# A change to a kernel

A Trainium2 kernel in raw Bass. Each change is traced through the code before it is run; then its result is given, and at the end why.

## The inputs

From the reference program:

~~~python
D_MODEL = 1024
BATCH = 1
SEQ = 256
DEPTH = 2
N_A_LAYERS = DEPTH // 2
N_B_LAYERS = DEPTH - N_A_LAYERS
CHUNK = 128
GMLP_WIDTH = 2 * D_MODEL
GMLP_GROUPS = 16
GMLP_GROUP_DIM = GMLP_WIDTH // GMLP_GROUPS
N_HEADS = 16
HEAD_DIM = D_MODEL // N_HEADS
Q_BLOCK = 128
FFN_HIDDEN = -(-8 * D_MODEL // (3 * 256)) * 256
EPS = 1e-6
CHUNK_2 = 64
HEAD_DIM_2 = 64
ROPE_THETA = 10000.0
D_FF = 2816
DSA_Q_BLOCK = 32
A_HEADS = D_MODEL // (4 * HEAD_DIM_2)
A_VDIM = 2 * HEAD_DIM_2
B_HEADS = D_MODEL // (2 * HEAD_DIM_2)
IDX_HEADS = 8
IDX_DIM = 32
TOPK_MAX = 256
C_HEADS = D_MODEL // HEAD_DIM_2
C_LEFT_CHUNKS = 8
MAX_REL = 256
REL_TABLE = MAX_REL + CHUNK_2
MIX_WIDTH = A_HEADS * A_VDIM + B_HEADS * HEAD_DIM_2
EVEN_SIZES = (2 * A_HEADS * HEAD_DIM_2, 2 * A_HEADS * HEAD_DIM_2, A_HEADS * A_VDIM,
              B_HEADS * HEAD_DIM_2, B_HEADS * HEAD_DIM_2, B_HEADS * HEAD_DIM_2,
              IDX_HEADS * IDX_DIM, IDX_DIM, IDX_HEADS)
EVEN_PROJ = sum(EVEN_SIZES)
def setup_inputs(seed=0):
    out = dict(first_inputs(seed))
    for name, value in second_inputs(seed + 1).items():
        if name != "x":
            out[name + "_2"] = value
    return out
def setup_inputs(seed=0):
    import zlib
    import numpy as np
    out = dict(_drawn_inputs(seed))
    spreads = {}
    factors = {'a_b_in': 5.176,
     'a_ln_g': 4.747,
     'a_ln_b': 52.954,
     'kv_ada_b': 2.995,
     'k_norm_g': 4.038,
     'b_q_norm_g': 3.518,
     'even_subln_2': 60.931,
     'odd_rel_bias_2': 5.204,
     'norm_g_2': 2.816}
    for name, (base, spread) in spreads.items():
        noise = np.random.default_rng([zlib.crc32(name.encode()), seed]).standard_normal(out[name].shape)
        drawn = base * np.exp(spread * noise) if base else spread * noise
        out[name] = __import__('jax').numpy.asarray(drawn.astype(out[name].dtype))
    for name, factor in factors.items():
        out[name] = (out[name] * factor).astype(out[name].dtype)
    return out
~~~

## The kernel

This version passes the check below. Parts that the changes do not touch are left out, as marked.

~~~python
from contextlib import ExitStack
import numpy as np
import concourse.bass as bass
from concourse import mybir
F32 = mybir.dt.float32
F32R = mybir.dt.float32r
ALU = mybir.AluOpType
ACT = mybir.ActivationFunctionType
AX_X = mybir.AxisListType.X
D = 1024
T = 256
F = 2816
# ... lines 13 to 70 left out
    out, at = [], 0
# ... lines 72 to 113 left out
COL, NCOL = {}, 0
# ... lines 115 to 119 left out
CST, NCST = {}, 0
# ... lines 121 to 160 left out
class Signal:
    def __init__(self, sem):
        self.sem, self.n, self.at = sem, 0, {}
# ... lines 164 to 171 left out
class Queue:
    def __init__(self, e):
        self.e, self.counting, self.seen = e, isinstance(e, Tally), {}
    def wait_ge(self, signal, key):
        v = signal.value(key, self.counting)
        if v > self.seen.get(id(signal), 0):
            self.seen[id(signal)] = v
            self.e.wait_ge(signal.sem, v)
    def then_inc(self, ins, signal, key):
        signal.n += 1
        signal.at[key] = signal.n
        ins.then_inc(signal.sem, 1)
class Ring:
    def __init__(self, bufs):
        self.bufs, self.turn, self.place, self.ends, self.before = bufs, 0, {}, {}, {}
# ... lines 187 to 190 left out
        before = self.before[key] = self.ends.get(i)
# ... lines 192 to 199 left out
def build(nc, c_d, w_d, col_d, cst_d, x_d, row_d, bs_d, ws_d, rel_d, out_d):
    ctx = ExitStack()
    with ctx:
        signals = []
        def signal(name):
            signals.append(Signal(ctx.enter_context(nc.semaphore("s_" + name))))
            return signals[-1]
# ... lines 207 to 210 left out
        at = [0]
# ... lines 212 to 235 left out
        cst = sb("cst", [128, CST["tri"][0]])
        col = sb("col", [128, NCOL])
# ... lines 238 to 255 left out
        xT = place("xT", [128, 8, T], F32, side)
# ... lines 257 to 270 left out
        dL = place("dL", [128, T], F32, big + 33792)
        lf = [place(f"lf{i}", [128, T], F32, big + 34816 + 1024 * i) for i in range(3)]
        dR = place("dR", [128, 4, T], F32, big + 38912)
        aq = place("aq", [128, 4, T], F32, big)
        ak = place("ak", [128, 4, T], F32, big + 4096)
        av = place("av", [128, 2, 512], F32, big + 8192)
        bq = place("bq", [128, 4, T], F32, big + 12288)
        bk = place("bk", [128, 4, T], F32, big + 16384)
        bv = place("bv", [128, 2, 512], F32, big + 20480)
        ix = place("ix", [128, 3, T], F32, big + 24576)
        iw = place("iw", [128, 2, 8], F32, big + 27648)
        sc = place("sc", [128, 2, T], F32, big + 28672)
        sel = place("sel", [128, 2, T], F32, big + 30720)
        rl = Ring([place(f"rl{i}", [128, 512], F32, big + 32768 + 2048 * i) for i in range(3)])
        oa = place("oa", [128, 4, T], F32, big + 38912)
        top8 = place("top8", [128, 2, 8], F32, big + 43008)
        oq = place("oq", [128, 8, T], F32, big)
        ok = place("ok", [128, 8, T], F32, big + 8192)
        ov = place("ov", [128, 2, 1024], F32, big + 16384)
        bT = place("bT", [128, 16, T], F32, big + 24576)
        turned = cact[:, 0:2 * T].rearrange("p (n t) -> p n t", n=2)
        rope_tab = {"cos32": Sb.bufs[0][:, :], "sin32": Sb.bufs[1][:, :], "cos64": turned[:, 0, :], "sin64": turned[:, 1, :]}
        def C(name):
            o, w = CST[name]
            return cst[:, o:o + w]
        def colat(name, i=0):
            return col[:, COL[name] + i:COL[name] + i + 1]
        def pcols(name, i):
            return col[:, COL[name] + 8 * i:COL[name] + 8 * i + 8]
        def modcols(sec):
            return mod[:, 8 * sec:8 * sec + 8]
        def bc4(ap, n=4):
            return ap.unsqueeze(1).to_broadcast([128, n, ap.shape[-1]])
        def along(columns):
            return columns.unsqueeze(2).to_broadcast([128, columns.shape[-1], 128])
        def tokens(buf):
            return buf[:, :, :].rearrange("p a t -> p (a t)")
        def tokens2(buf):
            return buf[:, :, :].rearrange("p (a b) t -> p a (b t)", a=2)
        PRE = {"a_out": ("pre_ffn_g", 0, 4, 3), "dn0": ("kv_norm_g", 0, 13, 12), "q": ("pre_mix_g", 1, 7, 6),
               "o": ("pre_ffn_g", 1, 10, 9)}
        DER = {key: n for n, key in enumerate(["first", "a_out", "dn0", "q", "o"] + [("row", n) for n in ("a_out", "dn0", "o", "dn1")])}
        def inputs_of(name):
            if name in PRE:
                return der[:, DER[name], :], modcols(PRE[name][3])
            return pcols("norm_g", PLAIN[name]), None
        PLAIN = {"dn1": 0, "dn2": 2, "even_out": 4, "dn3": 6, "dn4": 8, "odd_out": 10}
        STAT, OVER = {"y": 0, "x": 4}, {"y": 8, "x": 9}
        RY, RX = OVER["y"], OVER["x"]
        def sums(name, m, o):
            return ss[:, list(NORMS).index(name), m, o:o + 1]
        def cmask(name, qb):
            return C(name)[:, 128:256] if qb == 0 else C(name)
        ident = C("ident")
        bst = small[:, 0:48].rearrange("p (a g s) -> p a g s", a=2, g=4)
        mv = small[:, 48:52].rearrange("p (a s) -> p a s", a=2)
        rstd = small[:, 52:54]
        less_mean = small[:, 54:56]
        prod = small[0:64, 56:58]
        el = small[:, 58:60]
        nlam = small[:, 60:61]
        sub8 = small[:, 61:62]
        qg = small[:, 62:63]
        pst = [ctx.enter_context(nc.psum_tensor(f"pp{i}", [128, 2, 512], F32)) for i in range(4)]
        bank = [pst[i // 2][:, i % 2, :] for i in range(8)]
        class Pair:
            def __init__(self, i):
                self.tiles = pst[i][:, :, :].rearrange("p b (m t) -> p (b m) t", t=T)
                self.rows = pst[i][:, :, :]
        pairs = Ring([Pair(0), Pair(1), Pair(2)])
        fillp = Ring([Pair(0)])
        misc = Ring([bank[6], bank[7]])
        s_r, t_r, o_r = Ring([bank[2], bank[3]]), Ring([bank[4], bank[5]]), Ring([bank[6], bank[7]])
        rings = [ta, tb, Sb, Pb, PT, rl, pairs, fillp, misc, s_r, t_r, o_r]
        every, _ = stream()
        items = [it for it in every if it[0] != "rows"]
        row_off = {it[6]: it[1] for it in every if it[0] == "rows"}
        pieces = [i for i, it in enumerate(items) if it[0] == "mm"]
        order = {i: j for j, i in enumerate(pieces)}
        of_group = {}
        for j, i in enumerate(pieces):
            of_group.setdefault(items[i][6], []).append(j)
        s_raw = [signal(f"raw{i}_landed") for i in range(NRAW)]
        s_ld = {n: signal(n + "_landed") for n in ("c", "col", "xT", "x", "cst", "ws", "bin", "bs", "rel")}
        s_gain = signal("gain_landed")
        s_out = signal("out_stored")
        s_set = signal("constants_set")
        s_wh, s_wl, s_ada = signal("weight_hi"), signal("weight_lo"), signal("ada_taken")
        s_mm, s_stat, s_aux = signal("weights_multiplied"), signal("squares_summed"), signal("side_matmuls")
        s_sc, s_tr, s_pv = signal("scores"), signal("turned"), signal("values")
        s_hi, s_lo = signal("x_hi"), signal("x_lo")
        s_cact, s_sq, s_root, s_bias = signal("cact"), signal("squares"), signal("root"), signal("half_sums")
        s_gate, s_sideact = signal("gate"), signal("side_act")
        s_exp, s_pt = signal("exp"), signal("turned_copied")
        s_rs, s_mod, s_x, s_y = signal("rs"), signal("mod"), signal("x_new"), signal("y_scaled")
        s_prod, s_side = signal("product"), signal("side_dve")
        s_red, s_nrm = signal("negated_max"), signal("normalised")
        LAST = {}
        for name, gi in of_group:
            LAST[name] = max(gi, LAST.get(name, 0))
        def last_mm(name):
            return (name, LAST[name], "end")
        H_FREE = {3: "kv_v", 4: "gate1", 8: "bqk", 12: "ov"}
        def units(kind):
            out = []
            if kind == "even":
                for h in range(4):
                    for qb in range(2):
                        subs = [(aq[r, h, 128 * qb:128 * qb + 128], ak[r, h, 0:128 * (qb + 1)])
                                for r in (slice(0, 64), slice(64, 128))]
                        out.append(dict(u=len(out), h=h, tile=h, qb=qb, nk=128 * (qb + 1), rows=slice(0, 128), subs=subs,
                                        kind="a", last=qb == 1, first=qb == 0))
            qq, kk, heads = {"fox": (qT, kT, 16), "even": (bq, bk, 8), "odd": (oq, ok, 16)}[kind]
            t0 = len(out) // 2
            for h in range(heads):
                for qb in range(2):
                    r = slice(64 * (h % 2), 64 * (h % 2) + 64)
                    nk = 128 * (qb + 1)
                    out.append(dict(u=len(out), h=h, tile=t0 + h // 2, qb=qb, nk=nk, rows=r,
                                    subs=[(qq[r, h // 2, 128 * qb:128 * qb + 128], kk[r, h // 2, 0:nk])],
                                    kind={"fox": "f", "even": "b", "odd": "o"}[kind],
                                    last=h % 2 == 1 and qb == 1, first=h % 2 == 0 and qb == 0))
            return out
        class Fill:
            def __init__(self, steps):
                self.steps, self.done = steps, set()
            def step(self):
                said = next(self.steps, "end")
                if said == "end":
                    return False
                if said:
                    self.done.add(said)
                return True
            def until(self, name):
                while name not in self.done:
                    assert self.step(), name
            def finish(self):
                while self.step():
                    pass
        def st_row(kind, u, s):
            n = u["u"] if kind != "even" else 2 * u["u"] + s if u["u"] < 8 else 8 + u["u"]
            return n + {"fox": 0, "even": 32, "odd": 0}[kind]
        def attend(us, stages, fill, rate, needs, later, nibble=lambda: None):
            for i in range(len(us) + 5):
                for g in later[:]:
                    if next(g, "end") == "end":
                        later.remove(g)
                for lag, name in ((4, "turn"), (5, "values"), (2, "normalise"), (1, "exps"), (0, "scores")):
                    if 0 <= i - lag < len(us):
                        u = us[i - lag]
                        for at_u, at_lag, what in needs:
                            if u["u"] >= at_u and lag == at_lag:
                                fill.until(what)
                        if name in stages:
                            stages[name](u)
                for _ in range(rate(i)):
                    nibble()
                    if not fill.step():
                        break
                nibble()
            for g in later[:]:
                for _ in g:
                    pass
            later.clear()
        FOX_NEEDS = [(16, 0, "second"), (16, 5, "own")]
        EVEN_NEEDS = [(8, 0, "b")]
        ODD_NEEDS = [(16, 0, "second"), (16, 5, "own")]
# ... lines 438 to 450 left out
        def tensor_program(e):
# ... lines 452 to 664 left out
            def head_norm(key, ring=misc):
                q.wait_ge(s_sq, (key, 1))
                q.wait_ge(s_ld["cst"], 0)
# ... lines 668 to 907 left out
            head("dn4", "ov", 0, (s_sideact, ("v", "ov0", 1)))
            rs_row("dn4")
            whole("oq", 0, h(11), (s_side, ("oq", 0)))
            whole("ok", 0, h(11), (s_side, ("ok", 0)))
            cross(None, (pairs, misc))
            fill = Fill(odd_fill())
            for _ in range(4):
                fill.step()
            attention("odd", units("odd"), fill, odd_rate, ODD_NEEDS,
                      lambda u: ((lambda kb: ov[:, kb, 64 * u["h"]:64 * u["h"] + 64]), [(s_sideact, ("v", "ov%d" % (u["u"] // 16), 1))]),
                      lambda u: [(s_side, ("oq", u["u"] // 16)), (s_side, ("ok", u["u"] // 16))])
            end_attention("odd")
            fill.finish()
            pairs.ends[0] = fillp.ends.pop(0, pairs.ends[0])
            row_begin("odd_out", 1, (s_y, ("odd_out", 1, 1)))
            tail("odd_out", h(12))
            ffn(5, "odd_out")
            for c in range(2):
                turning("dn5", 1, c)()
        class Ahead:
            def __init__(self, make):
                self.make, self.item, self.part, self.used = make, 0, 0, 0
            def upto(self, j):
                while self.item <= pieces[min(j, len(pieces) - 1)] and self.item < len(items):
                    self.rest()
            def rest(self):
                if self.part:
                    while self.part:
                        self.quarter()
                else:
                    self.make(self.item, 0, 1)
                    self.item += 1
            def quarter(self):
                i = self.item
                if items[i][0] == "ada":
                    self.make(i, 0, 1)
                    self.item += 1
                    return
                self.make(i, self.part, 4)
                self.part = (self.part + 1) % 4
                self.item += self.part == 0
            def nibble(self):
                i = self.item
                if i < len(items) and (items[i][0] == "ada" or order[i] - NW < self.used):
                    self.quarter()
            def group(self, name, gi, between=None, ahead=NW, upto=None):
                for n, j in enumerate(of_group[(name, gi)][:upto]):
                    if between and n == 1:
                        between()
                    self.upto(j + (ahead if n == 0 else NW) - 1)
                    self.used = j + 1
            def tail(self, name):
                self.upto(of_group[(name, 1)][-1] + 2)
            def steps(self, name, gi, mode):
                js = of_group[(name, gi)]
                for j in js:
                    self.upto(j)
                    kt, n = items[pieces[j]][4:6]
                    for _ in range(kt if j != js[-1] else n // 128 if mode == "T" else 2):
                        yield
                    self.used = j + 1
        def taken(i):
            return (s_mm, ("piece", order[i])) if items[i][0] == "mm" else (s_ada, i)
        def scalar_program(e):
            q = Queue(e)
            def make(i, part, parts):
                if items[i][0] == "ada":
                    return
                j, (kt, n) = order[i], items[i][4:6]
                w = kt * n // parts
                c = slice(part * w, part * w + w)
                q.wait_ge(s_raw[i % NRAW], i // NRAW)
                if j >= NW:
                    q.wait_ge(s_mm, ("piece", j - NW))
                q.then_inc(e.activation(wh[j % NW][:, c], raw[i % NRAW][:, c], ACT.Copy), s_wh, (j, part))
                s_wh.at[j] = s_wh.n
            ahead = Ahead(make)
            def root_tables():
                q.wait_ge(s_set, "eps")
                e.activation(warm[:, :], eps[0:1, :], ACT.Sqrt)
# ... lines 988 to 994 stand in the diff
                q.wait_ge(s_stat, ("x0", 7))
                b = misc.of(("stat", "x0"))
                q.then_inc(e.activation(root[:, :], b[:, 0:T], ACT.Sqrt, bias=eps[:, 0:1], scale=1.0 / D), s_root, "x0")
            def first_h(tiles):
                for m in tiles:
                    s = tb.of(("h", 0, m - m % 2))
                    q.wait_ge(s_y, ("h", 0, m))
                    q.then_inc(e.activation(hh[:, m, :], s[:, m % 4, :], ACT.Identity, bias=modcols(0)[:, m:m + 1]), s_hi, ("h", 0, m, 1))
                    s_hi.at["h", 0, m, 0] = s_hi.n
            def half_square(key, src, m, half):
                name, which = key
                o = STAT[which] + half
                q.then_inc(e.activation(junk[half][:, :], src, ACT.Square, accum_out=sums(name, m, o)), s_sq, (*key, m, half))
            def half_bias(key, m):
                name, which = key
                halved = which == "y" and NORMS[name]["halve"]
                q.wait_ge(s_set, "eps")
                q.wait_ge(s_sq, (*key, m, 0))
                o = STAT[which]
                q.then_inc(e.activation(sums(name, m, o + 2), sums(name, m, o), ACT.Identity, bias=(eps4 if halved else eps)[:, 0:1],
                                        scale=(4.0 if halved else 1.0) / D), s_bias, (*key, m))
            def root_of(key, m):
                name, which = key
                halved = which == "y" and NORMS[name]["halve"]
                o = STAT[which]
                q.wait_ge(s_bias, (*key, m))
                q.wait_ge(s_sq, (*key, m, 1))
                q.then_inc(e.activation(sums(name, m, o + 3), sums(name, m, o + 1), ACT.Sqrt, bias=sums(name, m, o + 2),
                                        scale=(4.0 if halved else 1.0) / D), s_root, (*key, m))
            def y_square(name, g, m):
                q.wait_ge(s_mm, (name, g, m))
                half_square((name, "y"), bank_of(name, g, m), m, g)
            def y_first(name):
                for m in range(2):
                    y_square(name, 0, m)
                    half_bias((name, "y"), m)
            def hi_of(hv, m, c):
                if hv == 3:
                    q.wait_ge(s_mm, (H_FREE[3], 1, m))
                    src = h3[:, m, 4 * c:4 * c + 4, :]
                else:
                    src = hf[:, 4 * c:4 * c + 4, :]
                q.wait_ge(*hf_done(hv, m, c))
                q.then_inc(e.activation(hh[:, 4 * c:4 * c + 4, 128 * m:128 * m + 128], src, ACT.Copy), s_hi, ("h", hv, 4 * c, m))
                for k in range(4 * c, 4 * c + 4):
                    s_hi.at["h", hv, k, m] = s_hi.n
            def shifted(name, hv, m):
                q.wait_ge(s_aux, ("hT", hv, m, 1))
                acols, shift = inputs_of(name)
                q.wait_ge(s_side, ("der", name))
                if hf_taken[0]:
                    q.wait_ge(*hf_taken[0])
                b = misc.of(("hT", hv, m, 1))
                for i in range(4):
                    k = 4 + i
                    ins = e.activation(hf[:, k, :], b[:, 128 * i:128 * i + 128], ACT.Identity, bias=shift[:, k:k + 1], scale=acols[:, k:k + 1])
                q.then_inc(ins, s_sideact, ("hf", hv, m, 1))
                hf_taken[0] = (s_lo, ("h", hv, 7, m))
            hf_taken = [None]
            def boundary(name):
                hv = NORMS[name]["hv"]
                for m in range(2):
                    y_square(name, 1, m)
                    root_of((name, "y"), m)
                    if hv is not None:
                        for c in range(2):
                            q.wait_ge(s_x, (name, m, c))
                            half_square((name, "x"), x[:, m, 512 * c:512 * c + 512], m, c)
                            if c == 0:
                                half_bias((name, "x"), m)
                        root_of((name, "x"), m)
                        if NORMS[name]["early"]:
                            shifted(name, hv, m)
                        for c in range(2):
                            hi_of(hv, m, c)
                    else:
                        q.wait_ge(s_aux, ("hT", 14, m, 1))
                        q.then_inc(e.activation(out_t[:, 4:8, 128 * m:128 * m + 128],
                                                misc.of(("hT", 14, m, 1))[:, :].rearrange("p (c t) -> p c t", c=4), ACT.Copy),
                                   s_sideact, ("out", m))
# ... lines 1075 to 1251 left out
            q.wait_ge(s_ld["c"], 0)
# ... lines 1253 to 1275 left out
            def gelu_u(g):
# ... lines 1277 to 1280 left out
                q.wait_ge(s_ld["col"], 0)
# ... lines 1282 to 1379 left out
        def vector_program(e):
# ... lines 1381 to 1385 left out
            def make(i, part, parts):
                r = raw[i % NRAW]
                if items[i][0] == "ada":
# ... lines 1389 to 1396 left out
                    q.wait_ge(s_ld["col"], 0)
                    o = mod[:, 2 * c:2 * c + 2]
                    q.then_inc(tt(o, o, col[:, COL["ada_b"] + 2 * c:COL["ada_b"] + 2 * c + 2], ALU.add), s_mod, ("mod", c))
# ... lines 1400 to 1408 left out
            def scaled(key, gains, sec, add_one):
                q.wait_ge(s_mod, ("sec", sec))
                q.wait_ge(s_ld["col"], 0)
                q.then_inc(stt(der[:, DER[key], :], modcols(sec), 1.0 if add_one else 0.0, gains, ALU.add, ALU.mult),
                           s_side, ("der", key))
            def first_h_of(j, acols, ready):
# ... lines 1415 to 1419 left out
                for m in (2 * j, 2 * j + 1):
                    o = s[:, m % 4, :]
                    q.then_inc(stt(o, xT[:, m, :], acols[:, m:m + 1], rsx[:, :], ALU.mult, ALU.mult), s_y, ("h", 0, m))
# ... lines 1423 to 1511 left out
            def diagonal(name, gains, sec):
# ... lines 1513 to 1516 left out
                q.wait_ge(s_ld["cst"], 0)
# ... lines 1518 to 1770 left out
            def spatial_bias(g):
                q.wait_ge(s_ld["bs"], 0)
# ... lines 1773 to 1779 left out
            q.wait_ge(s_ld["bin"], 0)
# ... lines 1781 to 1797 left out
            q.wait_ge(s_ld["ws"], 0)
            q.wait_ge(s_ld["cst"], 0)
# ... lines 1800 to 1831 left out
            q.wait_ge(s_ld["x"], 0)
# ... lines 1833 to 1869 left out
            diagonal("o", pcols("post_mix_g", 1), 8)
            fill = Fill(fox_fill())
            attention("fox", units("fox"), fill, fox_rate, FOX_NEEDS, lambda u: (cmask("causal", u["qb"]), []), split_fox)
            fill.finish()
            lp = col[0:64, COL["lam"]:COL["lam"] + 4].rearrange("p (a b) -> p a b", b=2)
            q.then_inc(tt(prod, lp[:, :, 0], lp[:, :, 1], ALU.mult), s_side, "prod")
            q.then_inc(e.tensor_scalar(sub8, colat("subln"), 1.0 - LAMBDA_INIT, None, ALU.mult), s_side, "sub8")
            q.wait_ge(s_sideact, "lam")
            q.then_inc(stt(nlam, el[:, 1:2], LAMBDA_INIT, el[:, 0:1], ALU.subtract, ALU.subtract), s_side, "nlam")
            y_first("o")
            ahead.tail("o")
            boundary("o")
            ffn(1, "o", pcols("post_ffn_g", 1), 11)
            boundary("dn1")
            ffn(2, "dn1")
            boundary("dn2")
            rs_diagonal("dn2")
            ahead.group("av", 0)
            rs_row("dn2")
            q.wait_ge(s_side, ("rs", "dn2"))
            for name in ("cos32", "sin32", "cos64", "sin64"):
                q.then_inc(tt(rope_tab[name], C(name), rsx[:, :], ALU.mult), s_side, ("tab", name))
            ahead.group("idx", 0)
            def idx_rest():
                rope("idx", 0, "32", 3, ix[:, :, :], 1.0)
                q.wait_ge(s_aux, "iw")
                for n in range(2):
                    q.then_inc(e.tensor_scalar(iw[:, n, :], misc.of("iw")[:, 128 * n:128 * n + 8], sums("dn2", n, RX), 0.0625,
                                               ALU.mult, ALU.mult), s_side, ("iw", n))
            ahead.group("aqk", 0, between=idx_rest)
            ahead.group("aqk", 1, between=lambda: rope("aqk", 0, "64", 4, aq[:, :, :], 0.125))
            t_acc = ("iw", 1)
            for qb in (1, 0):
                nk = 128 * (qb + 1)
                o = sc[:, qb, 0:nk]
                for j in range(8):
                    q.wait_ge(s_sideact, ("rl", qb, j))
                    q.wait_ge(s_side, t_acc)
                    r = rl.of(("rl", qb, j))[:, 0:nk]
                    if j == 0:
                        ins = e.tensor_scalar(o, r, iw[:, qb, 0:1], None, ALU.mult)
                    else:
                        ins = stt(o, r, iw[:, qb, j:j + 1], o, ALU.mult, ALU.add)
                    t_acc = ("sc", qb, j)
                    q.then_inc(ins, s_side, t_acc)
                q.wait_ge(s_side, t_acc)
                t_acc = ("sc", qb)
                q.then_inc(tt(o, o, cmask("chunk", qb), ALU.add), s_side, t_acc)
            ahead.group("bv", 0, between=lambda: rope("aqk", 1, "64", 4, ak[:, :, :], 1.0))
            fill = Fill(even_fill())
            attention("even", units("even"), fill, even_rate, EVEN_NEEDS,
                      lambda u: (cmask("chunk", u["qb"]), []) if u["kind"] == "a" else (sel[:, u["qb"], 0:u["nk"]], [(s_side, ("sel", 1))]),
                      split_even)
            fill.finish()
            y_first("even_out")
            ahead.tail("even_out")
            boundary("even_out")
            ffn(3, "even_out")
            boundary("dn3")
            ffn(4, "dn3")
            boundary("dn4")
            rs_diagonal("dn4")
            ahead.group("ov", 0)
            rs_row("dn4")
            q.wait_ge(s_side, ("rs", "dn4"))
            ahead.group("oq", 0)
            odd_q(0, pairs)
            ahead.group("ok", 0)
            odd_k(0, pairs)
            fill = Fill(odd_fill())
            for _ in range(4):
                fill.step()
            attention("odd", units("odd"), fill, odd_rate, ODD_NEEDS,
                      lambda u: (bT[:, u["h"], 256 - u["nk"]:256], [(s_ld["rel"], 0)]), split_odd)
            fill.finish()
            y_first("odd_out")
            ahead.tail("odd_out")
            boundary("odd_out")
            ffn(5, "odd_out")
            boundary("dn5")
# ... lines 1950 to 1957 stand in the diff
                src = w_d[off:off + 128 * kt * n].rearrange("(p f) -> p f", p=128)
                e.dma_start(raw[i % NRAW][:, 0:kt * n], src).then_inc(s_raw[i % NRAW].sem, 16)
            ov_d = out_d.rearrange("(k p) t -> p k t", p=128)
            for m in range(2):
                t = slice(128 * m, 128 * m + 128)
                q.wait_ge(s_y, ("hf", 14, m, 0))
                e.dma_start(ov_d[:, 0:4, t], out_t[:, 0:4, t]).then_inc(s_out.sem, 16)
                q.wait_ge(s_sideact, ("out", m))
                e.dma_start(ov_d[:, 4:8, t], out_t[:, 4:8, t]).then_inc(s_out.sem, 16)
            q.wait_ge(s_out, "all")
        def pool_program(e):
            q = Queue(e)
            q.then_inc(e.memset(ones, 1.0), s_set, "ones")
            e.memset(eps4[:, :], 4.0 * EPS)
            q.then_inc(e.memset(eps[:, :], EPS), s_set, "eps")
            q.wait_ge(s_raw[NRAW - 1], 0)
            o = CST["tri"][0]
            e.dma_start(cst[:, :], cst_d[:, 0:o]).then_inc(s_ld["cst"].sem, 16)
            e.dma_start(tri[:, :], cst_d[:, o:o + 128]).then_inc(s_ld["cst"].sem, 16)
            e.dma_start(wsT[:, :, :], ws_d.rearrange("s (g t) -> s g t", g=16)).then_inc(s_ld["ws"].sem, 16)
            e.dma_start(binr[:, :], row_d.partition_broadcast(128)).then_inc(s_ld["bin"].sem, 16)
            e.dma_start(bsb[:, :, :].rearrange("p g t -> p (g t)"), bs_d.partition_broadcast(128)).then_inc(s_ld["bs"].sem, 16)
            e.dma_start(x[:, :, :].rearrange("p m f -> p (m f)"),
                        w_d[row_off["x"]:row_off["x"] + 256 * D].rearrange("(p f) -> p f", p=128)).then_inc(s_ld["x"].sem, 16)
            def gain_row(name, before):
                q.wait_ge(s_y, (before, 1, 1))
                l, i = NORMS[name]["row"]
                o = row_off["gains", l] + D * i
                e.dma_start(gain[:, :], w_d[o:o + D].partition_broadcast(128)).then_inc(s_gain.sem, 16)
            gain_row("dn2", "dn1")
            gain_row("even_out", "dn2")
            gain_row("dn3", "even_out")
            gain_row("dn4", "dn3")
            gain_row("odd_out", "dn4")
            q.wait_ge(s_mm, last_mm("dn4"))
            e.dma_start(bT[:, :, :], rel_d).then_inc(s_ld["rel"].sem, 16)
            gain_row("dn5", "odd_out")
        for slot, s in enumerate(s_raw):
            s.at = {n: 16 * (n + 1) for n in range(len(items) // NRAW + 1)}
# ... lines 1997 to 2002 stand in the diff
            program(Tally())
        for ring in rings:
            ring.restart()
        for s in signals:
            s.n = 0
        block = ctx.enter_context(nc.Block())
        @block.tensor
        def _(e):
            tensor_program(e)
        @block.scalar
        def _(e):
            scalar_program(e)
        @block.vector
        def _(e):
            vector_program(e)
        @block.gpsimd
        def _(e):
            pool_program(e)
        @block.sync
        def _(e):
            sync_program(e)
def pack_stream(inputs):
    items, total = stream()
    out = np.empty((total,), np.float32)
    for kind, off, parts, k0, kt, n, tag in items:
        blocks = []
        for src, lead, g in parts:
            a = inputs[src]
            for i in lead:
                a = a[i]
            a = a[128 * k0:128 * (k0 + kt)]
            for p in g:
                if p[0] == "zero":
                    blocks.append(np.zeros((128 * kt, p[1]), np.float32))
                else:
                    blocks.append(a[:, p[1]:p[2]])
        w = blocks[0] if len(blocks) == 1 else np.concatenate(blocks, axis=1)
        if kind == "ada":
            w = w.reshape(1024, 2, 128).transpose(2, 1, 0)
        else:
            w = w.reshape(kt, 128, n).transpose(1, 0, 2)
        out[off:off + 128 * kt * n] = w.reshape(-1)
    return out
def pack_columns(inputs):
    def c(a):
        return np.asarray(a).reshape(-1, 128).T
    f16 = inputs["kv_b_f"]
    lam = inputs["even_lambda_2"][0].T
    made = {
        "ada_b": c(inputs["ada_b"]), "kv_ada_b": c(inputs["kv_ada_b"]),
        "pre_mix_g": c(inputs["pre_mix_g"]), "post_mix_g": c(inputs["post_mix_g"]),
        "pre_ffn_g": c(inputs["pre_ffn_g"]), "post_ffn_g": c(inputs["post_ffn_g"]),
        "kv_norm_g": c(inputs["kv_norm_g"]), "a_b_u": c(inputs["a_b_in"][0, :2048]),
        "a_ln_g": c(inputs["a_ln_g"]), "a_ln_b": c(inputs["a_ln_b"]), "norm_g": c(inputs["norm_g_2"]),
        "subln": c(inputs["even_subln_2"]), "q_norm": c(np.tile(inputs["b_q_norm_g"][0], 2)),
        "k_norm": c(np.tile(inputs["k_norm_g"], 2)), "b_f": c(np.tile(f16, 8)),
        "lam": np.concatenate([lam, np.zeros((64, 4), np.float32)], axis=0),
    }
    return np.ascontiguousarray(np.concatenate([made[n] for n, _ in COLS], axis=1))
def lay_out_bias(rel):
    q, k = np.arange(128)[:, None] + 128, np.arange(T)[None, :]
    out = rel[:, np.maximum(q - k + 63, 0)].transpose(1, 0, 2)
    return np.ascontiguousarray(np.where((k // 64 <= q // 64)[:, None, :], out, np.float32(-BIG)))
def kernel(**inputs):
    import concourse.bacc as _bacc
    from concourse.bass_utils import run_bass_kernel_spmd as _run
    inputs = {k: np.asarray(a) for k, a in inputs.items()}
    arrays = {
        "c": np.ascontiguousarray(inputs["c"].reshape(-1)),
        "w": pack_stream(inputs), "cols": pack_columns(inputs), "csts": constants(),
        "xT": np.ascontiguousarray(inputs["x"][0].T),
        "bin": np.ascontiguousarray(inputs["a_b_in"][0, 2048:]),
        "bs": np.ascontiguousarray(inputs["a_b_s"][0].reshape(-1)),
        "ws": np.ascontiguousarray(inputs["a_w_s"][0].transpose(2, 0, 1).reshape(128, 2048)),
        "rel": lay_out_bias(inputs["odd_rel_bias_2"][0]),
    }
    nc = _bacc.Bacc("TRN2", target_bir_lowering=False, num_devices=1)
    aps = {n: nc.dram_tensor("in_" + n, a.shape, F32, kind="ExternalInput").ap() for n, a in arrays.items()}
    out = nc.dram_tensor("out_T", (D, T), F32, kind="ExternalOutput").ap()
    build(nc, aps["c"], aps["w"], aps["cols"], aps["csts"], aps["xT"], aps["bin"], aps["bs"], aps["ws"], aps["rel"], out)
    r = _run(nc, [{"in_" + n: a for n, a in arrays.items()}], core_ids=[0])
    return np.ascontiguousarray(r.results[0]["out_T"].T)[None]
~~~

## The check

Each version is built for the chip and then run in the instruction-level simulator with its race detector on. The run must end, and the outputs must be finite and agree with the reference within bounds. A version can fail by a data race, a semaphore race, a deadlock, NaN or inf, wrong values, a read of memory that it has not written, or a refusal by the build. The simulator fills memory that was never written with NaN and refuses most reads of bytes that still belong to an earlier tile.

## Change 1, to the kernel above

~~~diff
--- before.py
+++ after.py
@@ -988,7 +988,7 @@
             def square(i):
                 if i % 4 == 0:
                     ta.begin(("sq", "x0", i // 4), (s_stat, ("x0", i // 4 * 4 + 3)))
-                q.wait_ge(s_ld["xT"], 0)
+                q.wait_ge(s_ld["xT"], i // 4)
                 q.then_inc(e.activation(ta.of(("sq", "x0", i // 4))[:, i % 4, :], xT[:, i, :], ACT.Square), s_sq, ("x0", i))
             def first_root():
                 q.wait_ge(s_set, "eps")
@@ -1950,8 +1950,10 @@
         def sync_program(e):
             q = Queue(e)
             e.dma_start(cact[:, :], c_d.partition_broadcast(128)).then_inc(s_ld["c"].sem, 16)
+            for i in range(2):
+                e.dma_start(xT[:, 4 * i:4 * i + 4, :], x_d.rearrange("(k p) t -> p k t", p=128)[:, 4 * i:4 * i + 4, :]).then_inc(
+                    s_ld["xT"].sem, 16)
             e.dma_start(col[:, :], col_d).then_inc(s_ld["col"].sem, 16)
-            e.dma_start(xT[:, :, :], x_d.rearrange("(k p) t -> p k t", p=128)).then_inc(s_ld["xT"].sem, 16)
             for i, (kind, off, parts, k0, kt, n, tag) in enumerate(items):
                 if i >= NRAW:
                     q.wait_ge(*taken(i - NRAW))
@@ -1997,6 +1999,7 @@
         for s in s_ld.values():
             s.at = {0: 16}
         s_ld["cst"].at = {0: 32}
+        s_ld["xT"].at = {0: 16, 1: 32}
         s_out.at = {"all": 64}
         s_gain.at = {name: 16 * (n + 1) for n, name in enumerate(name for name in NORMS if "row" in NORMS[name])}
         for program in (tensor_program, scalar_program, vector_program, pool_program, sync_program):
~~~

### Trace

1. The diff, in order.
 - `square(i)` in the scalar program: the wait on `s_ld["xT"]` changes its key from `0` to `i // 4`.
 - `sync_program`: the single load of `xT` after `col` becomes two loads of tiles 0..3 and 4..7, placed before `col`. Each carries `.then_inc(s_ld["xT"].sem, 16)`.
 - Signal table: `s_ld["xT"].at = {0: 16, 1: 32}`.

2. Shapes of the new loads. `xT` is placed as `[128, 8, T]` float32 with T = 256. For i = 0 the destination is `xT[:, 0:4, :]`, and for i = 1 it is `xT[:, 4:8, :]`. The DRAM source is rearranged `(k p) t -> p k t` with p = 128, so D = 1024 gives k = 8, and the slices take k 0..3 and 4..7. Both sides are 128 × 4 × 256, with partitions in dim 0. The halves are disjoint and together cover 8 × 256 elements, as the old load did. There is no cast and no PSUM operand, so the operands are legal for a DMA from SP.

3. Values that the waits resolve to. `s.at = {0: 16}` is given to every load signal, then the new line overrides the `xT` entry before `program(Tally())` runs. `Queue.wait_ge` asks `signal.value(key, self.counting)`; the body of `value` is left out, but the tables are printed. Trips: i = 0 asks key 0, value 16. For i = 1..3 the value is again 16 and `seen` suppresses the wait. i = 4 asks key 1, value 32, and waits. For i = 5..7 it is suppressed. The total posted is 2 × 16 = 32, so neither wait can starve.

4. Could the later half be read early by another engine? The vector program's `stt(o, xT[:, m, :], acols..., rsx...)` uses `rsx`. The scalar's `first_root` waits on `("x0", 7)` of `s_stat`, the sum over all eight squares, and square 7 follows the wait for 32. Lines 1415 to 1419, which hold the vector's own waits, are left out. Nothing printed shows a reader of tiles 4..7 freed by the value 16.

5. Does the reordering starve `col`? Its semaphore is separate, its wait value is still 16, and it carries no wait in front of it on SP. The stream loop still follows all of these loads. That closes.

6. Is the wait for 16 met only by the first load? SP issues load 0 and load 1 back to back: no `wait_ge` stands between the two trips of `for i in range(2)`. Both are therefore in flight together on one semaphore. The Trainium skill's DMA page states that a DMA's 16 is made up of separate +1 writes from SDMA engines that finish independently, and that with two DMAs in flight on one semaphore a wait can pass before the earlier has landed, because the later one's early completions fill the count.

7. With numbers. The slowest dim on both sides is 128, so k = 16 engines for each load. Suppose 15 engines have posted for load 0 and one of those fast engines has also posted for load 1: the semaphore reads 15 + 1 = 16. `square(0)` passes while the slow engine's 8 partitions of tiles 0..3 are still being written. Issue order on SP does not repair this, since that page says completion is not FIFO per issuing engine. So the wait for 16 can be met by different sets of increments.

8. Do other signals in this kernel have the same form? `s_ld["cst"]` takes two DMAs but its only key is 32, the full sum. `s_out` is waited on at 64, its full sum. Each `s_raw` slot has its own semaphore, and SP waits on `taken(i - NRAW)` before reusing a slot. Each `gain_row` waits on `s_y` of the `before` norm before it issues. The partial threshold with a second DMA unordered behind it appears only in the new `xT` lines. The wait for 32 at i = 4 is the full sum and is sound.

9. Weighing. Shapes, capacity and progress are clean. The one fault is the threshold 16 on `s_ld["xT"]`, whose increments come from two unordered loads; it exists on every schedule because no wait separates the issues. The resulting early read of `xT` tiles 0..3 would be a data race, but it follows from the ambiguous wait. The expected first report is a semaphore race at `square(0)`'s wait.

Verdict before the run: it fails with a semaphore race (chance of passing: 7 in 100).

### Result

The version failed with a semaphore race.

~~~text
SemaphoreRace: Activation (I-10116) waits for semaphore $109 s_xT_landed >= 16, which can be met by SP (I-15345) (incremented it to 16) and also by SP (I-15346) (incremented it to 32): on hardware the wait may pass after either.
~~~

## Trying a fix

Steps 6 and 7 found this fault: Activation (I-10116), the wait of `square(0)` for `s_xT_landed` >= 16, can be met by SP (I-15345) or SP (I-15346), the two unordered loads. Each half needs a semaphore of its own, which keeps the early start.

~~~diff
--- before.py
+++ after.py
@@ -352,5 +352,5 @@
             of_group.setdefault(items[i][6], []).append(j)
         s_raw = [signal(f"raw{i}_landed") for i in range(NRAW)]
-        s_ld = {n: signal(n + "_landed") for n in ("c", "col", "xT", "x", "cst", "ws", "bin", "bs", "rel")}
+        s_ld = {n: signal(n + "_landed") for n in ("c", "col", "xT", "xT_late", "x", "cst", "ws", "bin", "bs", "rel")}
         s_gain = signal("gain_landed")
         s_out = signal("out_stored")
@@ -989,5 +989,5 @@
                 if i % 4 == 0:
                     ta.begin(("sq", "x0", i // 4), (s_stat, ("x0", i // 4 * 4 + 3)))
-                q.wait_ge(s_ld["xT"], i // 4)
+                q.wait_ge(s_ld[("xT", "xT_late")[i // 4]], 0)
                 q.then_inc(e.activation(ta.of(("sq", "x0", i // 4))[:, i % 4, :], xT[:, i, :], ACT.Square), s_sq, ("x0", i))
             def first_root():
@@ -1953,5 +1953,5 @@
             for i in range(2):
                 e.dma_start(xT[:, 4 * i:4 * i + 4, :], x_d.rearrange("(k p) t -> p k t", p=128)[:, 4 * i:4 * i + 4, :]).then_inc(
-                    s_ld["xT"].sem, 16)
+                    s_ld[("xT", "xT_late")[i]].sem, 16)
             e.dma_start(col[:, :], col_d).then_inc(s_ld["col"].sem, 16)
             for i, (kind, off, parts, k0, kt, n, tag) in enumerate(items):
@@ -2000,5 +2000,4 @@
             s.at = {0: 16}
         s_ld["cst"].at = {0: 32}
-        s_ld["xT"].at = {0: 16, 1: 32}
         s_out.at = {"all": 64}
         s_gain.at = {name: 16 * (n + 1) for n, name in enumerate(name for name in NORMS if "row" in NORMS[name])}
~~~

Each semaphore now gets one load of 16, and the default table `{0: 16}` makes every wait a full sum. `square(4)` waits on the late half, and `("x0", 7)` of `s_stat` orders later readers through all eight squares. One semaphore is added. The remaining risk is a reader of tiles 4..7 in left-out lines that waits only on `s_ld["xT"]`; the chain through `rsx` likely covers it. Chance of passing: 93 in 100.

The patched version passed the check.

The run confirms that the ambiguous wait is gone and that no reader in the left-out lines failed under the new signals; the patched version was not run on a chip. The patch cures the fault: each wait on a half now counts one load in full. It adds no order between the loads and keeps both the split and the place before `col`, at the price of one more semaphore. The printed lines show no other place to mend. The forecast's chain through `rsx` is marked as likely, since it rests on left-out lines.

## Why change 1 failed

The Trainium skill's DMA page gives the rule: a DMA's 16 is a sum of separate engine completions, so a wait for part of what two DMAs in flight post to one semaphore does not prove that the earlier has landed. Before the change a single load fed the `xT` signal, and 16 was its full sum.

A chip can be harmed too: `square(0)` could read partitions of `xT` not yet landed.

The trace in hindsight. The verdict was right, and for the real cause. Steps 6 and 7 decided it, and they hold: no wait stands between the two issues, and a count of 15 + 1 = 16 leaves one engine's 8 partitions (128 / 16) missing. Step 4 left the vector reader in `first_h_of` open because its waits are left out; the patched version passed without a change there. Step 3 rested on the left-out body of `value`; the message's threshold bears it out for key 0. The early read of `xT` in step 9 was not reported; the message names only the ambiguous wait.

To carry over. When one load is split into several DMAs that count on one semaphore, check whether any wait uses less than the full sum while the increments of a later DMA are ordered neither after that wait nor after the increments that it counts; if so, that wait does not prove that the first part has landed.
